# A change to a kernel

A Trainium2 kernel in Tile for eight cores. Each change is traced through the code before it is run; then its result is given, and at the end why.

## The inputs

From the reference program:

~~~python
D_MODEL = 1024
BATCH = 1
SEQ = 1024
DEPTH = 1
MEM_LEN = 256
POOL_WIDTH = 512
POOL_GROUPS = 4
POOL_GROUP_DIM = POOL_WIDTH // POOL_GROUPS
POOL_WINDOWS = (2, 4, 8, 16)
MEM_HEADS = 4
MEM_HEAD_DIM = 128
MEM_WIDTH = MEM_HEADS * MEM_HEAD_DIM
RWKV_HEAD_DIM = 64
RWKV_WIDTH = D_MODEL
RWKV_HEADS = RWKV_WIDTH // RWKV_HEAD_DIM
DECAY_LORA = 64
ICLR_LORA = 64
VRES_LORA = 32
GATE_LORA = 128
RWKV_COLS = 3 * RWKV_WIDTH + DECAY_LORA + ICLR_LORA + GATE_LORA
N_BRANCH = 3
OFF_Q = POOL_WIDTH
OFF_RWKV = OFF_Q + MEM_WIDTH
OFF_GATE = OFF_RWKV + RWKV_COLS
IN_COLS = OFF_GATE + N_BRANCH * D_MODEL
D_FF = 2816
CONV_WIDTH = 3
NORM_EPS = 1e-6
LNX_EPS = 64e-5
L2_EPS = 1e-12
kernel_name = "hybrid_pool_rwkv7_memxattn_convffn"
~~~

## The kernel

This version passes the check below. Parts that the changes do not touch are left out, as marked.

~~~python
import concourse.bass as bass
import concourse.tile as tile
from concourse import mybir
from concourse.kernels.custom_comms.mesh import tile_mesh_allgather_device, tile_mesh_alltoall_device
BF = mybir.dt.bfloat16
F32 = mybir.dt.float32
I32 = mybir.dt.int32
U8 = mybir.dt.uint8
AL = mybir.AluOpType
AF = mybir.ActivationFunctionType
AX = mybir.AxisListType
S = 1024
D = 1024
OFF_Q = 512
OFF_R = 1024
OFF_G = 4352
DFF = 2816
CDEC = 0.6065306597126334
ALL = [list(range(8))]
# ... lines 20 to 36 left out
def kernel(tc: tile.TileContext, ins: dict, outs: list) -> None:
    nc = tc.nc
    mm = nc.tensor.matmul
    V = nc.vector
    A = nc.scalar
    G = nc.gpsimd
    cst = tc.alloc_tile_pool(name="cst", bufs=1)
    mnp = tc.alloc_tile_pool(name="mnp", bufs=1)
    pd = tc.alloc_tile_pool(name="pd", bufs=2, space=bass.MemoryType.PSUM)
    psm = tc.alloc_tile_pool(name="psm", bufs=2, space=bass.MemoryType.PSUM)
    pg = tc.alloc_tile_pool(name="pg", bufs=2, space=bass.MemoryType.PSUM)
    OFFS = dict(hA=0, hB=9216, wr=18432, wl=30720, wq=49472, wp=57664, mem=65856, wkv=69952)
    o_ = 34816
    for n_, sz in (("kva", 4096), ("vm", 2048), ("pr", 2048), ("prT", 2048), ("qT", 1024), ("kvo", 512), ("mn", 2048)):
        OFFS[n_] = o_
        o_ += sz
    assert o_ <= 49472
    o_ = 72000
    for n_, sz in (("mT", 4096), ("hp", 2368), ("zp", 2368), ("ic", 2080), ("s2", 2368), ("s4", 1792), ("pool_t", 1056)):
        OFFS[n_] = o_
        o_ += sz
# ... lines 58 to 64 stand in the diff
    SL = [sb0 + i * 2080 for i in range(13)]
    nb = SL[12] + 2080
    for n_, sz in (("AR", 4096), ("Bt", 2048), ("ke", 2048), ("Kt", 2048), ("GT", 2048), ("Arb", 2048), ("Aak", 2048), ("Ark", 2048),
                   ("X0", 2048), ("XT0", 2048), ("MT", 2048), ("RP", 2048), ("TPa", 2048), ("TPb", 2048),
                   ("vtok", 2048), ("btok", 2048), ("ktok", 2048), ("SS", 2176), ("wdec", 256), ("wgu", 256), ("WC", 64)):
        OFFS[n_] = nb
        nb += sz
    RE = nb
# ... lines 73 to 79 stand in the diff
    for n_, sz in (("tgs", 6272), ("tgr", 6272), ("m0", 2112)):
        OFFS[n_] = o_
# ... lines 82 to 91 stand in the diff
    assert o_ <= 65856
    OFFS["ofl"] = OFFS["mg"]
    OFFS["ob"] = OFFS["og"]
    o_ = TG
    for n_, sz in (("act", 5632), ("c0", 3072), ("c1", 3072), ("d0", 1024)):
        OFFS[n_] = o_
        o_ += sz
    OFFS["d1"] = o_
    o_ += 1024
    def T(name, shape, dt, off=None, **kw):
        return mnp.tile(list(shape), dt, name=name, offset=OFFS[name] if off is None else off, **kw)
# ... lines 103 to 108 left out
    def side(name, shape=(128, 512), dt=F32, tag=None):
        if tag is None:
            if split[0]:
                tag = "g"
            else:
                turn[0] ^= 1
                tag = "gt"[turn[0]]
        return pg.tile(list(shape), dt, name=name, tag=tag, bufs=1)
# ... lines 117 to 127 stand in the diff
    prA = cst.tile([9, 128], BF, name="prA")
    prD = cst.tile([79, 128], BF, name="prD")
    prB = cst.tile([88, 128], BF, name="prB")
    prC = cst.tile([47, 128], BF, name="prC")
    wdec = T("wdec", [128, 128], BF)
# ... lines 133 to 190 stand in the diff
    for p in range(2):
        G.iota(rowi[p * 64:p * 64 + 64, :], pattern=[[0, 64]], base=0, channel_multiplier=1)
# ... lines 193 to 198 left out
    V.scalar_tensor_tensor(cblk[:], bones[:], -1.0 / 64, ident[:], AL.mult, AL.add)
    hone = cst.tile([128, 2], BF, name="hone")
    G.memset(hone[:], 0.0)
    G.memset(hone[0:64, 0:1], 1.0)
# ... lines 203 to 210 stand in the diff
    V.tensor_tensor(xori[:], rowi[:], coli[:], AL.bitwise_xor)
    m_up = cst.tile([128, 64], U8, name="m_up")
# ... lines 213 to 217 left out
    lowf = T("lowf", [128, 64], F32, RB + 768)
# ... lines 219 to 245 left out
    halfneg = cst.tile([128, 1], F32, name="halfneg")
# ... lines 247 to 260 left out
    steps = []
    late = []
    cur = [None]
    def flush():
        while late:
            late.pop(0)()
    def fill(n=1):
# ... lines 268 to 279 left out
    def whole(n=1):
        flush()
        for _ in range(n):
            if cur[0] is None and not steps:
                return
            g_ = cur[0] or steps.pop(0)()
            cur[0] = None
            for _ in g_:
                pass
            flush()
# ... lines 290 to 293 left out
    def keepwarm(n, name):
        d_ = one(name)
        for _ in range(n):
            mm(d_[:], zer[:, 0:128], zer[:], start=True, stop=True)
    junk = cst.tile([128, 1024], BF, name="junk")
    ss = cst.tile([128, 16], F32, name="ss")
    rsx = cst.tile([128, 16], F32, name="rsx")
    prm = cst.tile([128, 88], F32, name="prm")
    prg = cst.tile([128, 8], F32, name="prg")
    warm = cst.tile([128, 4], F32, name="warm")
    def table(func):
        A.activation(warm[:, 0:1], onesb[:, 0:1], func)
# ... lines 306 to 311 stand in the diff
    hown = cst.tile([128, 8, 128], BF, name="hown")
    hA = T("hA", [128, 9, 4, 128], BF)
    hB = T("hB", [128, 9, 4, 128], BF)
    hk = lambda k: (hA if k < 4 else hB)
    G.memset(hA[:, 0, :, 110:128], 0.0)
    G.memset(hB[:, 0, :, 110:128], 0.0)
    ic = T("ic", [128, 4, 130], F32)
    tio = cst.tile([128, 130], F32, name="tio")
    G.iota(tio[:], pattern=[[1, 130]], base=-1, channel_multiplier=0, allow_small_or_imprecise_dtypes=True)
    ptab = cst.tile([128, 8], F32, name="ptab")
    G.iota(ptab[:], pattern=[[128, 8]], base=0, channel_multiplier=0, allow_small_or_imprecise_dtypes=True)
    pcol = cst.tile([128, 2], F32, name="pcol")
# ... lines 324 to 327 left out
    sg65 = T("sg65", [128, 16, 65], F32)
    G.memset(sg65[:, :, 0:1], 0.0)
    lz = T("lz", [128, 8, 256], BF)
    lzo = cst.tile([128, 256], BF, name="lzo")
# ... lines 332 to 336 left out
    with tc.collective(replica_groups=ALL, shared_outs=[hA8, hB8, lz[:]], sems=3) as cc:
        incs = []
        for kh in range(2):
            px = one(f"px8{kh}")
            for k in range(4):
                kq = 4 * kh + k
                mm(px[:, k * 128:(k + 1) * 128], xo[:, kq * 128:(kq + 1) * 128], dgx[:], start=True, stop=True)
            V.tensor_tensor(hown[:, 4 * kh:4 * kh + 4, :], px[:].rearrange("p (k c) -> p k c", k=4),
                            prg[:, 4 * kh:4 * kh + 4].unsqueeze(2).to_broadcast([128, 4, 128]), AL.mult)
            incs.append(cc.remote_dma_broadcast_einops((hA8, hB8)[kh], hown[:, 4 * kh:4 * kh + 4, :].rearrange("p k c -> p (k c)"),
                                                       remote_sem=cc.sems[kh], repeat="R p c -> S p R c"))
        plz = side("plz")
# ... lines 349 to 355 stand in the diff
        for sem_, inc_, t_ in zip(cc.sems, incs, (hA8, hB8, lz[:])):
            cc.wait_inc(sem_, inc_, acquire=[t_])
# ... lines 358 to 363 stand in the diff
    prd = cst.tile([128, 48], F32, name="prd")
    V.tensor_scalar(prd[:, 0:5], prm[:, 0:5], -1.0, 1.0, AL.mult, AL.add)
    V.tensor_scalar(prd[:, 5:7], prm[:, 5:7], 0.5, None, AL.mult)
    V.tensor_scalar(prd[:, 7:8], prm[:, 7:8], -1.0, None, AL.mult)
    V.tensor_scalar(prd[:, 8:9], prm[:, 8:9], 0.5, None, AL.mult)
# ... lines 369 to 404 stand in the diff
        pcv = side("pcv", (128, 1024), BF)
        nc.tensor.transpose(pcv[:, 0:88], prB[:], ident[0:88, 0:88])
        nc.tensor.transpose(pcv[:, 88:135], prC[:], ident[0:47, 0:47])
        nc.tensor.transpose(pcv[:, 136:215], prD[:], ident[0:79, 0:79])
        V.tensor_copy(prm[:, 9:88], pcv[:, 136:215])
        V.tensor_copy(cvw[:, 0:132], pcv[:, 0:132])
        V.tensor_scalar(prd[:, 24:27], pcv[:, 132:135], 0.5, None, AL.mult)
# ... lines 412 to 429 stand in the diff
    def s_gate(b_, half):
        def run():
            p_ = side(f"pgt{b_}{half}")
            for k in range(8):
                mm(p_[:], wr[:, k, 3 + b_, :], hk(k)[:, 1 + 4 * half:5 + 4 * half, k % 4, :], start=(k == 0), stop=(k == 7))
                yield
            def ev():
                A.activation(tgs[:, 4 * half:4 * half + 4, b_, 2:130], p_[:].rearrange("p (r c) -> p r c", r=4), AF.Tanh, scale=0.5, bias=prd[:, 24 + b_:25 + b_])
                if (b_, half) == (2, 1):
                    G.tensor_copy(tgs[:, 1:8, :, 0:2], tgs[:, 0:7, :, 128:130])
                    tgr = W["tgr"] = T("tgr", [128, 8, 3, 130], BF)
                    tile_mesh_alltoall_device(tc, tgr[:].rearrange("p r b c -> p r (b c)"), tgs[:].rearrange("p r b c -> p r (b c)"), replica_groups=ALL)
# ... lines 442 to 454 left out
    def s_q():
# ... lines 456 to 462 left out
    def s_vm():
# ... lines 464 to 470 left out
    def s_sc(g2):
        def run():
# ... lines 473 to 477 left out
            def ev():
                V.tensor_reduce(mx[:, 2 * g2:2 * g2 + 2], pss[:].rearrange("p (a b) -> p a b", a=2), AX.X, AL.max)
                V.tensor_scalar(mx[:, 2 * g2:2 * g2 + 2], mx[:, 2 * g2:2 * g2 + 2], -sc, None, AL.mult)
                for i in range(2):
                    hh = 2 * g2 + i
                    A.activation(pr[:, hh, :], pss[:, i * 256:(i + 1) * 256], AF.Exp, scale=sc, bias=mx[:, hh:hh + 1],
                                 accum_out=sme[:, hh:hh + 1])
                if g2 == 1:
                    V.reciprocal(sme[:], sme[:])
                    for hh in range(4):
                        V.tensor_scalar(pr[:, hh, :], pr[:, hh, :], sme[:, hh:hh + 1], None, AL.mult)
            late.append(ev)
        return run
    def s_pt():
# ... lines 492 to 497 left out
    def s_po():
# ... lines 499 to 504 left out
        def ev():
            A.activation(oT[:, :, 2:130], po[:].rearrange("p (a b) -> p a b", a=4), AF.Copy)
            G.tensor_copy(hx[:, 0:8].rearrange("p (a b) -> p a b", b=2), oT[:, :, 128:130])
            G.tensor_copy(hx[:, 8:24].rearrange("p (a b) -> p a b", b=2), xT[:, :, 128:130])
            tile_mesh_allgather_device(tc, hxr[:, 1:9, :], hx[:], "R p c -> S p R c", replica_groups=ALL)
# ... lines 510 to 518 left out
    def s_zp(g2):
        def run():
# ... lines 521 to 527 left out
            def ev():
# ... lines 529 to 541 left out
    def s_mix(g2):
        def run():
            pmx = side(f"pmx{g2}")
            for i in range(2):
                mm(pmx[:, i * 130:(i + 1) * 130], plw[:, 2 * g2 + i, :], pool_t[:, 2 * g2 + i, :], start=True, stop=True)
            yield
            def ev():
                for i in range(2):
                    g = 2 * g2 + i
                    A.activation(mix[:, g, :], pmx[:, i * 130:(i + 1) * 130], AF.Identity, scale=prm[:, 16 + g:17 + g], bias=prd[:, 12 + g:13 + g])
            late.append(ev)
        return run
    mtp = cst.tile([128, 2, 3, 130], BF, name="mtp")
    CB = [(0, 3), (3, 3), (6, 2)]
    def s_m0(c0, cn, br):
        def run():
            wt, rh = ((W["wpp"], mix), (W["wpm"], oT))[br]
# ... lines 559 to 562 left out
            for i in range(cn):
                for g in range(4):
                    mm(p_[:, i * 130:(i + 1) * 130], wt[:, g, (c0 + i) * 128:(c0 + i + 1) * 128], rh[:, g, :], start=(g == 0), stop=(g == 3))
                yield
            def ev():
                V.scalar_tensor_tensor(mtp[:, br, 0:cn, :], W["tgr"][:, c0:c0 + cn, 2 * br, :], 1.0, p_[:, 0:cn * 130].rearrange("p (a b) -> p a b", a=cn), AL.add, AL.mult)
                if br == 1:
                    G.tensor_tensor(m0[:, c0:c0 + cn, :], mtp[:, 0, 0:cn, :], mtp[:, 1, 0:cn, :], AL.add)
            late.append(ev)
        return run
    gfpost = cst.tile([128, 1024], BF, name="gfpost")
# ... lines 574 to 583 stand in the diff
        wdma(out=t[:], in_=ins["w_ffn_down"][0, 256 * j:256 * (j + 1)].rearrange("(k p) c -> p k c", p=128))
        wdw[2 * j] = t[:, 0, :]
        wdw[2 * j + 1] = t[:, 1, :]
    zps = {}
    HS = [slice(0, 512), slice(512, 1024)]
    def zmm(t, half, kh):
        if t not in zps:
            zps[t] = big(f"z{t}")
# ... lines 592 to 599 stand in the diff
    def lmix(t, z, t1):
        src = lz[:, :, t * 128:t * 128 + 128]
        z3 = z[:].rearrange("p (r c) -> p r c", r=8)
        t3 = t1[:].rearrange("p (r c) -> p r c", r=8)
        V.scalar_tensor_tensor(z3[:, :, 1:128], src[:, :, 0:127], prm[:, t:t + 1], t3[:, :, 1:128], AL.mult, AL.add)
        V.scalar_tensor_tensor(z3[:, 1:8, 0:1], src[:, 0:7, 127:128], prm[:, t:t + 1], t3[:, 1:8, 0:1], AL.mult, AL.add)
        V.tensor_copy(z[:, 0:1], t1[:, 0:1])
    def s_load(lst, last=False):
        for wn, src, n in lst:
            wt = W[wn] = T(wn, [128, n, 1024], BF)
            for i in range(n // 2):
                wdma(out=wt[:, 2 * i:2 * i + 2, :], in_=ins[src][0, 256 * i:256 * i + 256].rearrange("(k p) c -> p k c", p=128))
        if last:
# ... lines 613 to 631 stand in the diff
        y = cst.tile([128, n], F32, name=name + "y")
        t = cst.tile([128, n], F32, name=name + "t")
        yb = T(name + "b", [128, n, 64], BF)
        ops = [lambda: V.tensor_scalar(x[:], src, eps, None, AL.add),
               lambda: V.tensor_scalar(y[:].bitcast(I32), x[:].bitcast(I32), -0.5, float(0x5F3759DF), AL.mult, AL.add)]
        for _ in range(2):
# ... lines 638 to 647 left out
    def head_bcast(ps, yb, t0, n):
        for i in range(n):
            mm(ps[:, i * 128:(i + 1) * 128], yb[:, (t0 + i) * 2:(t0 + i) * 2 + 2, :].rearrange("p a b -> p (a b)"), ident[:],
               start=True, stop=True)
        return ps
    zk, zrr, zv = (T(f"zr{t}", [128, 1024], BF) for t in (2, 3, 4))
    zl = T("zr0", [128, 1024], BF)
    t1l = T("t1_0", [128, 1024], F32)
# ... lines 656 to 662 stand in the diff
    lmix_t1(0, t1l)
# ... lines 664 to 670 stand in the diff
    zmm(3, 1, 0)
    zmm(3, 0, 1)
    mix_rows(2, zk, t1k)
    tw = T("tw", [128, 1024], F32)
    ta = T("ta", [128, 1024], F32)
    cum = T("cum", [128, 16, 65], F32)
# ... lines 677 to 679 left out
    for i, sl in enumerate(HS):
# ... lines 681 to 683 left out
    def twx(i):
        sl = HS[i]
# ... lines 686 to 704 left out
    for i, sl in enumerate(HS):
        pa = side(f"pa{i}")
# ... lines 707 to 731 stand in the diff
    A.activation(Wi[:], cum[:, :, 1:65], AF.Exp, scale=CDEC)
    WC = T("WC", [128, 16], F32)
# ... lines 734 to 745 stand in the diff
    Aak = T("Aak", [128, 2, 8, 64], BF)
    Ark = T("Ark", [128, 2, 8, 64], BF)
# ... lines 748 to 774 left out
    cpX(0)
    cpG(0)
# ... lines 777 to 784 stand in the diff
    vtok = T("vtok", [128, 8, 2, 64], BF)
    AZ = T("AZ", [128, 2, 8, 2, 64], BF)
# ... lines 787 to 789 left out
    bon = T("bon", [128, 1024], BF)
    gg = T("gg", [128, 1024], BF)
    sgd = T("sgd", [128, 1024], BF)
    def tok_mm(src_of, name):
        ps = side(name, (128, 1024), BF)
        for tt in range(8):
# ... lines 796 to 805 stand in the diff
    def u_K(h, i):
        ps = side(f"gK{h}{i}")
# ... lines 808 to 812 left out
        else:
            def ev():
                A.activation(Ark[:, h], q8(ps[:]), AF.Copy)
                G.tensor_tensor(Ark[:, h], Ark[:, h], bc8(mb_upe), AL.mult)
            late.append(ev)
    def u_v(half):
        pv = side(f"pv{half}")
        for t_ in range(4):
            tt = 4 * half + t_
            mm(pv[:, t_ * 128:(t_ + 1) * 128], zv[:, tt * 128:(tt + 1) * 128], cblk[:], start=True, stop=True)
        late.append(lambda: A.activation(vtok[:, 4 * half:4 * half + 4].rearrange("p q h v -> p (q h v)"), pv[:], AF.Copy))
    def u_b():
        ps = tok_mm(lambda tt: Bt[:, 2 * tt:2 * tt + 2, :].rearrange("p c t -> p (c t)"), "ptb")
        V.tensor_copy(btok[:], ps)
    def u_k():
        ps = tok_mm(lambda tt: Kt[:, 2 * tt:2 * tt + 2, :].rearrange("p c t -> p (c t)"), "ptk")
        V.tensor_copy(ktok[:], ps)
    def u_z(h):
        pz = side(f"pz{h}")
        for q, p in units:
            mm(pz[rows(p), q * 64:(q + 1) * 64], Aak[rows(p), h, q, :], vtok[rows(p), q, h, :], start=True, stop=True)
        late.append(lambda: A.activation(AZ[:, h, :, 1, :], q8(pz[:]), AF.Copy))
# ... lines 835 to 838 left out
    def b_gate():
        A.activation(sgd[:], zg[:], AF.Tanh, scale=0.5)
        G.tensor_scalar(sgd[:], sgd[:], 0.5, 0.5, AL.mult, AL.add)
    def b_lmix():
# ... lines 843 to 845 left out
    pbs = {}
    def b_gmm(half):
        sl = HS[half]
        pgu = side(f"pgu{half}")
        mm(pgu[:], wgu[:], sgd[:, sl], start=True, stop=True)
        A.activation(gg[:, sl], pgu[:], AF.Copy)
        A.activation(ggw[:, sl], pgu[:], AF.Copy, scale=prm[:, 10:11])
    def b_bmm(half):
        pbs[half] = side(f"pb{half}")
        mm(pbs[half][:], bonr[:], rkr[:, HS[half]], start=True, stop=True)
    def b_bon(half, i):
        sl = slice(512 * half + 256 * i, 512 * half + 256 * i + 256)
        V.tensor_tensor(bon[:, sl], pbs[half][:, 256 * i:256 * i + 256], zv[:, sl], AL.mult)
    def b_bon2(qt):
        sl = slice(256 * qt, 256 * qt + 256)
        V.scalar_tensor_tensor(bon[:, sl], bon[:, sl], prm[:, 11:12], gg[:, sl], AL.add, AL.mult)
    def b_bonh(half):
        b_bmm(half)
        b_bon(half, 0)
        b_bon(half, 1)
# ... lines 866 to 875 stand in the diff
            pt = one(f"pt{k}{h}")
            for q, p in units:
# ... lines 878 to 881 left out
        flush()
        for u in midA[k]:
# ... lines 884 to 898 left out
        flush()
        for u in midB[k]:
            u()
    PQ = T("PQ", [128, 2, 8, 2, 64], BF)
    for h in range(2):
        pq = pd.tile([128, 8, 2, 64], F32, name=f"pq{h}", tag="d")
        for q, p in units:
# ... lines 906 to 913 stand in the diff
    pM = pd.tile([128, 2, 8, 64], F32, name="pM", tag="d")
    for p in range(2):
        mm(pM[:, p], ident[:], bc8(m_eq), start=True, stop=False)
    for h in range(2):
        for q, p in units:
            mm(pM[rows(h), p, q, :], PQ[rows(p), h, q, 0, :], btok[rows(p), q, h, :], start=False, stop=(q == 7))
    pN = pd.tile([128, 2, 8, 64], F32, name="pN", tag="d")
    for h in range(2):
        for q, p in units:
            mm(pN[rows(h), p, q, :], btok[rows(p), q, h, :], PQ[rows(p), h, q, 1, :], start=True, stop=False)
            mm(pN[rows(h), p, q, :], ktok[rows(p), q, h, :], vtok[rows(p), q, h, :], start=False, stop=True)
    for qh in range(2):
        qs = slice(4 * qh, 4 * qh + 4)
        A.activation(MT[:, :, qs, :], pM[:, :, qs, :], AF.Copy)
# ... lines 928 to 941 stand in the diff
        for q, p in units:
            mm(pY[rows(h), p, q, :], PQ[rows(p), h, q, 1, :], Arb[rows(p), h, q, :], start=True, stop=False)
            mm(pY[rows(h), p, q, :], vtok[rows(p), q, h, :], Ark[rows(p), h, q, :], start=False, stop=True)
        if h:
            for p in range(2):
                A.activation(Yb[:, :, p, :], pY[:, p], AF.Copy)
    yo = T("yo", [128, 8, 130], BF)
# ... lines 949 to 956 left out
    def tail_a(hf):
        sl = HS[hf]
        V.tensor_tensor(y[:, sl], pYa[hf], Yb[:, 4 * hf:4 * hf + 4].rearrange("p q a t -> p (q a t)"), AL.add)
        A.activation(ysq[:, sl], y[:, sl], AF.Square)
    def tail_b(hf):
        pvv[hf] = side(f"pvv{hf}", tag="t")
        for tt in range(4):
            mm(pvv[hf][:, tt * 2:tt * 2 + 2], ysq[:, 512 * hf + tt * 128:512 * hf + (tt + 1) * 128], hmean[:], start=True, stop=True)
    def tail_g(hf):
        sl = HS[hf]
        V.tensor_tensor(yg[:, sl], y[:, sl], ggw[:, sl], AL.mult)
    def tail_c(hf):
        pby = side(f"pby{hf}", tag="t")
        head_bcast(pby, nyb[hf], 0, 4)
        sl = HS[hf]
        V.tensor_tensor(y1[:, sl], yg[:, sl], pby[:], AL.mult)
    def tail_d(hf):
        sl = HS[hf]
        V.tensor_tensor(yo[:, 4 * hf:4 * hf + 4, 2:130], y1[:, sl].rearrange("p (r c) -> p r c", r=4),
                        bon[:, sl].rearrange("p (r c) -> p r c", r=4), AL.add)
    def t_newton():
        nyb[0], o_ = newton_ops(pvv[0][:, 0:8], 8, 64e-5, "ny0")
        nops.extend(o_)
    def n2():
# ... lines 981 to 988 stand in the diff
            pS = one(f"pS{c}")
            for h in range(2):
                mm(pS[rows(h), 0:64], MT[rows(h), p, q, :], SS[rows(h), c, :], start=True, stop=True)
            V.scalar_tensor_tensor(SS[:, c + 1, :], pS[:, 0:64], WC[:, c:c + 1], NW[:, p, q, :], AL.mult, AL.add)
        if c == 3:
            intra_y(1)
# ... lines 995 to 997 left out
        if c >= 3:
            for cc in ((1, 2, 3) if c == 3 else (c,)):
                qq, pp = divmod(cc, 2)
                for h in range(2):
                    o_ = pYa[cc // 8][rows(h), (cc % 8) * 64:(cc % 8 + 1) * 64]
                    mm(o_, SS[rows(h), cc, :], RP[rows(h), pp, qq, :], start=True, stop=False)
                    mm(o_, SS[rows(h), cc, :], AR[rows(h), 1, cc, :], start=False, stop=True)
        for u in acts.get(c, []):
# ... lines 1006 to 1026 stand in the diff
    steps += m0steps
    drain()
# ... lines 1029 to 1036 stand in the diff
        load_dn(j)
    m0, wpr, wo = W["m0"], W["wpr"], W["wo"]
    pO = [pd.tile([128, 1024], F32, name="pO", tag="d"), side("pO2", tag="t")]
# ... lines 1040 to 1073 left out
    for i in range(2):
        sl = slice(4 * i, 4 * i + 4)
# ... lines 1076 to 1085 left out
    for j in range(11):
        cv = []
        for gv in range(2):
# ... lines 1089 to 1102 left out
        for half in range(2):
            sl = slice(half * 512, half * 512 + 512)
# ... lines 1105 to 1108 left out
    for k in range(8):
        nc.tensor.transpose(px1[:, k * 128:(k + 1) * 128], x1[:, k, 2:130], ident[:])
    xrow = T("xrow", [128, 1024], BF, OFFS["x1g"])
    A.activation(xrow[:], px1[:], AF.Copy)
    A.activation(junk[:], pF[:], AF.Square, accum_out=ss[:, 11:12])
    rs3 = rstd1(ss[:, 11:12], "rs3", 1024, 1e-6)
    ofl = T("ofl", [128, 1024], F32)
# ... lines 1116 to 1122 stand in the diff
        p_.release()
~~~

## The check

Each version is built for the chip and then run in the instruction-level simulator with its race detector on. The run must end, and the outputs must be finite and agree with the reference within bounds. A version can fail by a data race, a semaphore race, a deadlock, NaN or inf, wrong values, a read of memory that it has not written, or a refusal by the build. The simulator fills memory that was never written with NaN and refuses most reads of bytes that still belong to an earlier tile. Tile gives a tile its slot at its first write; tiles of one tag take their slots in the order in which the code first writes them, while other ready work may be reordered; a deadlock over slots is found when the kernel is built.

## Change 1, to the kernel above

~~~diff
--- before.py
+++ after.py
@@ -58,7 +58,7 @@
     assert o_ <= 88384, o_
     OFFS["s8"] = OFFS["mT"]
     OFFS["s16"] = OFFS["mT"] + 1216
-    OFFS.update(wpr=0, wo=16384, wpp=49472, wpm=57664)
+    OFFS.update(wpr=49472, wo=65856, wpp=33088, wpm=41280)
     RB = 88384
     FS = [RB + i * 4160 for i in range(4)]
     sb0 = RB + 4 * 4160
@@ -73,7 +73,7 @@
     OFFS.update({"zr0": SL[0], "zr1": SL[1], "zr2": SL[2], "zr3": SL[3], "zr4": SL[4], "lor": SL[5], "sgd": SL[6],
                  "msk65": SL[7], "W65": SL[8], "Wi": SL[9], "fk": SL[10], "na": SL[11], "kk": SL[12], "sq": SL[10], "nkb": SL[8],
                  "ny0b": SL[9], "ny1b": SL[9] + 1024, "ggw": SL[5], "b1": SL[1], "rkr": SL[10], "gg": SL[11], "y": SL[12], "ysq": SL[3], "yg": FS[0], "y1": FS[0] + 2080,
-                 "bon": SL[2], "tw": FS[1], "ta": FS[0], "sg65": FS[2], "cum": FS[3], "NW": FS[2], "Yb": FS[3], "AZ": FS[0], "PQ": FS[1],
+                 "bon": SL[2], "zraw": FS[1], "tw": FS[1], "ta": FS[0], "sg65": FS[2], "cum": FS[3], "NW": FS[2], "Yb": FS[3], "AZ": FS[0], "PQ": FS[1],
                  "t1_0": FS[0], "t1_1": SL[7], "t1_2": OFFS["vtok"], "t1_3": OFFS["Arb"], "t1_4": FS[2]})
     o_ = (RE + 63) // 64 * 64
     TG = o_
@@ -82,10 +82,10 @@
         o_ += sz
     OFFS["lz"] = OFFS["tgr"] + 2304
     OFFS["yo"] = SL[0]
-    UPO = [65856, 74048, 33088, 41280] + [RB + 8192 * i for i in range(7)]
-    WDO = [RB + 7 * 8192 + 2048 * i for i in range(12)] + [2048 * i for i in range(10)]
+    UPO = [0, 8192, 16384, 24576] + [RB + 8192 * i for i in range(7)]
+    WDO = [RB + 7 * 8192 + 2048 * i for i in range(12)] + [49472 + 2048 * i for i in range(10)]
     assert WDO[11] + 2048 <= RE, (WDO[11], RE)
-    o_ = 49472
+    o_ = 33088
     for n_, sz in (("mg", 2112), ("sqo", 2112), ("og", 2112), ("x1", 2112), ("x1g", 2112), ("h2", 2112)):
         OFFS[n_] = o_
         o_ += sz
@@ -117,11 +117,12 @@
     w_in = ins["w_in"][0]
     mu = ins["mu_shift"]
     prG = cst.tile([8, 128], BF, name="prG")
-    nc.sync.dma_start(out=prG[:], in_=ins["norm_mix_pre"][0].rearrange("(r c) -> r c", c=128))
     wr = T("wr", [128, 8, 6, 128], BF)
     wl = T("wl", [128, 8, 2, 128], BF)
     xo = cst.tile([128, 1024], BF, name="xo")
     nc.sync.dma_start(out=xo[:], in_=ins["x"][0])
+    nc.sync.dma_start(out=wl[:].rearrange("p k t c -> p k (t c)"), in_=w_in[:, OFF_R + 3072:OFF_R + 3328].rearrange("(k p) c -> p k c", p=128))
+    nc.sync.dma_start(out=prG[:], in_=ins["norm_mix_pre"][0].rearrange("(r c) -> r c", c=128))
     pid_s = nc.sync.partition_id()
     def ldw(t, off):
         nc.sync.dma_start(out=wr[:, :, t, :], in_=w_in[:, bass.ds(pid_s * 128 + off, 128)].rearrange("(k p) c -> p k c", p=128))
@@ -133,58 +134,44 @@
     wgu = T("wgu", [128, 128], BF)
     rc = lambda ap: ap.rearrange("(r c) -> r c", c=128)
     dma = nc.sync.dma_start
-    dma(out=wl[:].rearrange("p k t c -> p k (t c)"), in_=w_in[:, OFF_R + 3072:OFF_R + 3328].rearrange("(k p) c -> p k c", p=128))
+    ldw(0, OFF_R + 1024)
+    dma(out=prA[2:5, :], in_=mu[0, 0:3072].rearrange("(j c) -> j c", c=1024)[:, bass.ds(pid_s * 128, 128)])
     for i, n in enumerate(["w0", "a0", "k_k", "k_a"]):
-        nc.scalar.dma_start(out=prA[5 + i:6 + i, :], in_=ins[n][:, :])
-    nc.scalar.dma_start(out=prA[0:2, :], in_=rc(mu[0, 3072:3328]))
-    ldw(0, OFF_R + 1024)
-    for j, t in ((1, 2), (0, 3), (2, 4)):
-        dma(out=prA[t:t + 1, :], in_=mu[0:1, bass.ds(pid_s * 128 + j * 1024, 128)])
-    mem = T("mem", [128, 2, 1024], BF)
-    dma(out=mem[:], in_=ins["mem"][0].rearrange("(t p) c -> p t c", p=128))
+        dma(out=prA[5 + i:6 + i, :], in_=ins[n][:, :])
+    dma(out=prA[0:2, :], in_=rc(mu[0, 3072:3328]))
     dma(out=wdec[0:64, :], in_=ins["w_up_decay"][0])
     dma(out=wdec[64:128, :], in_=ins["w_up_a"][0])
-    dma(out=prD[11:19, :], in_=rc(ins["mem_norm"]))
-    dma(out=prC[44:47, :], in_=ins["gate_b"][0])
-    ldw(1, OFF_R)
     dma(out=prD[0:1, :], in_=ins["r_k"].rearrange("a h n -> a (h n)"))
     dma(out=prD[1:2, :], in_=ins["ln_x_w"][:, :])
     dma(out=prD[2:3, :], in_=ins["ln_x_b"][:, :])
     dma(out=prD[3:7, :], in_=rc(ins["pool_b"][0]))
     dma(out=prD[7:11, :], in_=rc(ins["pool_scale"][0]))
+    dma(out=prD[11:19, :], in_=rc(ins["mem_norm"]))
     dma(out=prD[19:27, :], in_=rc(ins["norm_mix_post"][0]))
     dma(out=prD[27:35, :], in_=rc(ins["norm_ffn_pre"][0]))
     dma(out=prD[35:79, :], in_=rc(ins["conv_b"][0]))
     dma(out=prB[:], in_=ins["conv_w"][0, 0:2, :].rearrange("j (r c) -> (j r) c", c=128))
     dma(out=prC[0:44, :], in_=rc(ins["conv_w"][0, 2, :]))
+    dma(out=prC[44:47, :], in_=ins["gate_b"][0])
     dma(out=wgu[:], in_=ins["w_up_g"][0])
-    ldw(2, OFF_R + 2048)
     chain = []
-    def wdma(out, in_):
+    SYNC = mybir.DependencyInfo(mybir.DependencyClass.Sync, mybir.DependencyReason.DATA)
+    def wdma(out, in_, after=None):
         i_ = nc.sync.dma_start(out=out, in_=in_)
+        if after is not None:
+            tc.add_manual_dep(i_.ins, after.ins.name, SYNC, reason="keep this load behind an exchange")
         if len(chain) >= 3:
-            tc.add_manual_dep(i_.ins, chain[-3].ins.name, mybir.DependencyInfo(mybir.DependencyClass.Sync, mybir.DependencyReason.DATA),
+            tc.add_manual_dep(i_.ins, chain[-3].ins.name, SYNC,
                               reason="bound the loads in flight ahead of an exchange")
         chain.append(i_)
-    wkv = T("wkv", [128, 8, 128], BF)
-    wdma(out=wkv[:], in_=ins["w_mem_kv"][0].rearrange("(k p) c -> p k c", p=128))
-    wq = T("wq", [128, 8, 512], BF)
-    wp = T("wp", [128, 8, 512], BF)
-    def ldg(b_):
-        wdma(out=wr[:, :, 3 + b_, :], in_=w_in[:, bass.ds(pid_s * 128 + (OFF_G + 1024 * b_), 128)].rearrange("(k p) c -> p k c", p=128))
-    for b_ in range(3):
-        ldg(b_)
-    for t_, o_ in ((wq, OFF_Q), (wp, 0)):
-        for i in range(2):
-            wdma(out=t_[:, 4 * i:4 * i + 4], in_=w_in[512 * i:512 * i + 512, o_:o_ + 512].rearrange("(k p) c -> p k c", p=128))
-    plw = cst.tile([128, 4, 128], BF, name="plw")
-    wdma(out=plw[:], in_=ins["pool_w"][0].rearrange("g c d -> c g d"))
     ET = mybir.EngineType
     msched = tc.manual_schedule(engines={ET.PE, ET.DVE, ET.Activation, ET.Pool})
     msched.__enter__()
     ident = cst.tile([128, 128], BF, name="ident")
     onesb = cst.tile([128, 128], BF, name="onesb")
     G.memset(onesb[:], 1.0)
+    zer = cst.tile([128, 512], BF, name="zer")
+    G.memset(zer[:], 0.0)
     G.affine_select(out=ident[:], in_=onesb[:], pattern=[[-1, 128]], compare_op=AL.is_equal, fill=0.0, base=0, channel_multiplier=1)
     rowi = T("rowi", [128, 64], I32, RB + 0)
     coli = T("coli", [128, 64], I32, RB + 256)
@@ -203,8 +190,6 @@
     G.memset(hone[64:128, 1:2], 1.0)
     hmean = cst.tile([128, 2], BF, name="hmean")
     V.tensor_scalar(hmean[:], hone[:], 1.0 / 64, None, AL.mult)
-    zer = cst.tile([128, 512], BF, name="zer")
-    G.memset(zer[:], 0.0)
     epst = cst.tile([128, 1], F32, name="epst")
     G.memset(epst[:], 1e-6)
     xori = T("xori", [128, 64], I32, RB + 512)
@@ -306,6 +291,7 @@
     table(AF.Abs_reciprocal_sqrt)
     A.activation(junk[:], xo[:], AF.Square, accum_out=ss[:, 8:9])
     A.activation(rsx[:, 8:9], ss[:, 8:9], AF.Abs_reciprocal_sqrt, scale=1.0 / 1024, bias=epst[:])
+    keepwarm(7, "wu0")
     pG = side("pG", (128, 1024), BF)
     nc.tensor.transpose(pG[:, 0:8], prG[:], ident[0:8, 0:8])
     V.tensor_copy(prg[:], pG[:, 0:8])
@@ -349,7 +335,7 @@
         for t in range(2):
             for k in range(8):
                 mm(plz[:, t * 128:(t + 1) * 128], wl[:, k, t, :], hown[:, k, :], start=(k == 0), stop=(k == 7))
-        A.activation(lzo[:], plz[:, 0:256], AF.Copy)
+        lzc = A.activation(lzo[:], plz[:, 0:256], AF.Copy)
         G.memset(msk65[:], 1.0)
         G.memset(msk65[:, :, 0:1], 0.0)
         incs.append(cc.remote_dma_broadcast_einops(lz[:], lzo[:], remote_sem=cc.sems[2], repeat="R p c -> S p R c"))
@@ -358,6 +344,24 @@
     TP += [idfill(f"TP{k}", OFFS["TPa" if k % 2 else "TPb"]) for k in range(1, 3)]
     for g in range(4):
         G.memset(ic[:, g, 17:130], 1.0 / (2 << g))
+    for t_, o_ in ((1, OFF_R), (2, OFF_R + 2048)):
+        wdma(out=wr[:, :, t_, :], in_=w_in[:, bass.ds(pid_s * 128 + o_, 128)].rearrange("(k p) c -> p k c", p=128), after=lzc)
+    def ldg(b_):
+        wdma(out=wr[:, :, 3 + b_, :], in_=w_in[:, bass.ds(pid_s * 128 + (OFF_G + 1024 * b_), 128)].rearrange("(k p) c -> p k c", p=128))
+    wq = T("wq", [128, 8, 512], BF)
+    wp = T("wp", [128, 8, 512], BF)
+    ldg(0)
+    mem = T("mem", [128, 2, 1024], BF)
+    wdma(out=mem[:], in_=ins["mem"][0].rearrange("(t p) c -> p t c", p=128))
+    ldg(1)
+    for t_, o_ in ((wq, OFF_Q), (wp, 0)):
+        for i in range(2):
+            wdma(out=t_[:, 4 * i:4 * i + 4], in_=w_in[512 * i:512 * i + 512, o_:o_ + 512].rearrange("(k p) c -> p k c", p=128))
+    wkv = T("wkv", [128, 8, 128], BF)
+    wdma(out=wkv[:], in_=ins["w_mem_kv"][0].rearrange("(k p) c -> p k c", p=128))
+    plw = cst.tile([128, 4, 128], BF, name="plw")
+    wdma(out=plw[:], in_=ins["pool_w"][0].rearrange("g c d -> c g d"))
+    ldg(2)
     pA = side("pA", (128, 1024), BF)
     nc.tensor.transpose(pA[:, 0:9], prA[:], ident[0:9, 0:9])
     V.tensor_copy(prm[:, 0:9], pA[:, 0:9])
@@ -369,36 +373,13 @@
     V.tensor_scalar(prd[:, 9:10], prm[:, 8:9], -0.5, 1.0, AL.mult, AL.add)
     mT = T("mT", [128, 8, 256], BF)
     dmt = [T(f"dm{t}", [128, 128], BF, OFFS["mn"] + 256 * t) for t in range(2)]
-    for t in range(2):
-        A.activation(junk[:], mem[:, t, :], AF.Square, accum_out=ss[:, 9 + t:10 + t])
-    A.activation(rsx[:, 9:11], ss[:, 9:11], AF.Abs_reciprocal_sqrt, scale=1.0 / 1024, bias=epst[:])
     hp = T("hp", [128, 8, 146], BF)
     V.tensor_copy(hp[:, :, 18:146], hown[:])
-    for t in range(2):
-        V.tensor_scalar(dmt[t][:], ident[:], rsx[:, 9 + t:10 + t], None, AL.mult)
     xT = cst.tile([128, 8, 130], BF, name="xT")
     pxo = side("pxo", (128, 1024), BF)
     for k in range(8):
         nc.tensor.transpose(pxo[:, k * 128:(k + 1) * 128], xo[:, k * 128:(k + 1) * 128], ident[:])
     V.tensor_copy(xT[:, :, 2:130], pxo[:].rearrange("p (k c) -> p k c", k=8))
-    for t in range(2):
-        for kh in range(2):
-            pm = side(f"pm{t}{kh}")
-            for k in range(4):
-                kq = 4 * kh + k
-                mm(pm[:, k * 128:(k + 1) * 128], mem[:, t, kq * 128:(kq + 1) * 128], dmt[t][:], start=True, stop=True)
-            mo_ = mT[:, 4 * kh:4 * kh + 4, t * 128:(t + 1) * 128]
-            if kh:
-                V.tensor_copy(mo_, pm[:].rearrange("p (k c) -> p k c", k=4))
-            else:
-                A.activation(mo_, pm[:].rearrange("p (k c) -> p k c", k=4), AF.Copy)
-    pid_v = nc.vector.partition_id()
-    V.tensor_copy(pcol[:, 0:1], ptab[:, bass.ds(pid_v, 1)])
-    V.tensor_scalar(pcol[:, 1:2], pcol[:, 0:1], 1.0, None, AL.min)
-    for g in range(4):
-        V.tensor_scalar(ic[:, g, 0:17], tio[:, 0:17], pcol[:, 0:1], float(2 << g), AL.add, AL.min)
-    V.tensor_scalar(ic[:, :, 0:17], ic[:, :, 0:17], 1.0, None, AL.max)
-    V.reciprocal(ic[:, :, 0:17], ic[:, :, 0:17])
     cvw = cst.tile([128, 136], F32, name="cvw")
     bonr = cst.tile([128, 128], BF, name="bonr")
     def late_params():
@@ -412,18 +393,48 @@
         V.tensor_tensor(prd[:, 12:16], prm[:, 12:16], prm[:, 16:20], AL.mult)
         V.tensor_scalar(prd[:, 16:24], prm[:, 28:36], 0.5, None, AL.mult)
         V.tensor_scalar(bonr[:], bones[:], prm[:, 9:10], None, AL.mult)
+    pid_v = nc.vector.partition_id()
+    V.tensor_copy(pcol[:, 0:1], ptab[:, bass.ds(pid_v, 1)])
+    V.tensor_scalar(pcol[:, 1:2], pcol[:, 0:1], 1.0, None, AL.min)
+    for g in range(4):
+        V.tensor_scalar(ic[:, g, 0:17], tio[:, 0:17], pcol[:, 0:1], float(2 << g), AL.add, AL.min)
+    V.tensor_scalar(ic[:, :, 0:17], ic[:, :, 0:17], 1.0, None, AL.max)
+    V.reciprocal(ic[:, :, 0:17], ic[:, :, 0:17])
+    late_params()
     kvo = T("kvo", [128, 256], BF)
     kva = T("kva", [128, 8, 256], BF)
-    def s_kv():
+    def s_kv0():
+        for t in range(2):
+            A.activation(junk[:], mem[:, t, :], AF.Square, accum_out=ss[:, 9 + t:10 + t])
+        rm = cst.tile([128, 2], F32, name="rm")
+        G.tensor_scalar(rm[:], ss[:, 9:11], 1.0 / 1024, 1e-6, AL.mult, AL.add)
+        G.tensor_tensor(rm[:], rm[:], halfneg[:].to_broadcast([128, 2]), AL.pow)
+        for t in range(2):
+            V.tensor_scalar(dmt[t][:], ident[:], rm[:, t:t + 1], None, AL.mult)
+        return
+        yield
+    def s_kv1():
+        for t in range(2):
+            for kh in range(2):
+                pm = side(f"pm{t}{kh}")
+                for k in range(4):
+                    kq = 4 * kh + k
+                    mm(pm[:, k * 128:(k + 1) * 128], mem[:, t, kq * 128:(kq + 1) * 128], dmt[t][:], start=True, stop=True)
+                mo_ = mT[:, 4 * kh:4 * kh + 4, t * 128:(t + 1) * 128]
+                if kh:
+                    V.tensor_copy(mo_, pm[:].rearrange("p (k c) -> p k c", k=4))
+                else:
+                    A.activation(mo_, pm[:].rearrange("p (k c) -> p k c", k=4), AF.Copy)
+        return
+        yield
+    def s_kv2():
         pkv = side("pkv")
         for k in range(8):
             mm(pkv[:, 0:256], wkv[:, k, :], mT[:, k, :], start=(k == 0), stop=(k == 7))
-            if k % 2:
-                yield
-        def ev():
-            A.activation(kvo[:], pkv[:, 0:256], AF.Copy)
-            tile_mesh_allgather_device(tc, kva[:], kvo[:], "R p c -> S p R c", replica_groups=ALL)
-        late.append(ev)
+        A.activation(kvo[:], pkv[:, 0:256], AF.Copy)
+        tile_mesh_allgather_device(tc, kva[:], kvo[:], "R p c -> S p R c", replica_groups=ALL)
+        return
+        yield
     tgs = T("tgs", [128, 8, 3, 130], BF)
     W = {}
     G.memset(tgs[:, 0, :, 0:2], 0.0)
@@ -574,10 +585,10 @@
     upw = [None] * 11
     wdw = [None] * 22
     wup = ins["w_ffn_up"][0]
-    def load_up(j):
+    def load_up(j, after=None):
         t = T(f"up{j}", [128, 8, 2, 256], BF, UPO[j])
         for gv in range(2):
-            wdma(out=t[:, :, gv, :], in_=wup[:, gv * DFF + j * 256:gv * DFF + (j + 1) * 256].rearrange("(k p) c -> p k c", p=128))
+            wdma(out=t[:, :, gv, :], in_=wup[:, gv * DFF + j * 256:gv * DFF + (j + 1) * 256].rearrange("(k p) c -> p k c", p=128), after=after)
         upw[j] = t
     def load_dn(j):
         t = T(f"dn{j}", [128, 2, 1024], BF, WDO[2 * j])
@@ -592,8 +603,9 @@
         for k in range(4 * kh, 4 * kh + 4):
             mm(zps[t][:, half * 512:(half + 1) * 512], wr[:, k, t - 2, :], hk(k)[:, 1 + 4 * half:5 + 4 * half, k % 4, :],
                start=(k == 0), stop=(k == 7))
+    PM = {2: 3, 3: 2}
     def mix_rows(t, z, t1):
-        V.scalar_tensor_tensor(z[:, 1:1024], zps[t][:, 0:1023], prm[:, t:t + 1], t1[:, 1:1024], AL.mult, AL.add)
+        V.scalar_tensor_tensor(z[:, 1:1024], zps[t][:, 0:1023], prm[:, PM[t]:PM[t] + 1], t1[:, 1:1024], AL.mult, AL.add)
         V.tensor_copy(z[:, 0:1], t1[:, 0:1])
     def lmix_t1(t, t1):
         A.activation(t1[:].rearrange("p (r c) -> p r c", r=8), lz[:, :, t * 128:t * 128 + 128], AF.Copy, scale=prd[:, t:t + 1])
@@ -613,19 +625,7 @@
             wdma(out=gfpost[:], in_=ins["norm_ffn_post"][0:1, :].to_broadcast([128, 1024]))
         return
         yield
-    def s_loadA():
-        return s_load((("wpp", "w_proj_pool", 4), ("wpm", "w_proj_mem", 4)))
-    def s_loadB():
-        return s_load((("wpr", "w_proj_rwkv", 8), ("wo", "w_o", 8)), True)
-    def s_load1(js):
-        def run():
-            for j in js:
-                load_up(j)
-            return
-            yield
-        return run
-    steps += [s_gate(0, 0), s_kv, s_gate(0, 1), s_gate(1, 0), s_gate(1, 1), s_gate(2, 0), s_gate(2, 1), s_loadB,
-              s_q, s_zp(0), s_vm, s_sc(0), s_sc(1), s_zp(1), s_loadA, s_pt, s_po, s_mix(0), s_mix(1), s_load1((0, 1, 2, 3))]
+    steps += [s_gate(0, 0), s_gate(0, 1)]
     m0steps = [s_m0(c0, cn, br) for c0, cn in CB for br in range(2)]
     def newton_ops(src, n, eps, name):
         x = cst.tile([128, n], F32, name=name + "x")
@@ -656,7 +656,7 @@
     t1k = T("t1_2", [128, 1024], F32)
     t1r = T("t1_3", [128, 1024], F32)
     table(AF.Tanh)
-    keepwarm(6, "wu0")
+    keepwarm(3, "wu1")
     zmm(2, 0, 0)
     zmm(2, 1, 0)
     zmm(3, 0, 0)
@@ -664,7 +664,7 @@
     lmix(0, zl, t1l)
     zmm(2, 0, 1)
     zmm(2, 1, 1)
-    A.activation(t1k[:], zps[2][:], AF.Copy, scale=prd[:, 2:3])
+    A.activation(t1k[:], zps[2][:], AF.Copy, scale=prd[:, 3:4])
     lor = T("lor", [128, 1024], BF)
     A.activation(lor[0:64, :], zl[0:64, :], AF.Tanh)
     G.tensor_copy(lor[64:128, :], zl[64:128, :])
@@ -707,25 +707,11 @@
         mm(pa[:], wdec[64:128, :], lor[64:128, sl], start=True, stop=True)
         A.activation(ta[:, sl], pa[:], AF.Tanh, scale=0.5, bias=prd[:, 6:7])
     G.tensor_scalar(na[:], ta[:], -0.5, -0.5, AL.mult, AL.add)
-    A.activation(t1r[:], zps[3][:], AF.Copy, scale=prd[:, 3:4])
-    late_params()
-    V.tensor_copy(hp[:, 0:4, 0:18], hA[:, bass.ds(pid_v, 1), :, 110:128].rearrange("p o k c -> p (o k) c"))
-    V.tensor_copy(hp[:, 4:8, 0:18], hB[:, bass.ds(pid_v, 1), :, 110:128].rearrange("p o k c -> p (o k) c"))
+    A.activation(t1r[:], zps[3][:], AF.Copy, scale=prd[:, 2:3])
     mix_rows(3, zrr, t1r)
-    whole(1)
+    for _ in steps.pop(0)():
+        pass
     pbk = [head_bcast(one(f"pbk{i}"), nkb, 4 * i, 4) for i in range(2)]
-    z4 = []
-    t1v = T("t1_4", [128, 1024], F32)
-    for half in range(2):
-        z_ = side(f"z4{half}")
-        for k in range(8):
-            mm(z_[:], wr[:, k, 2, :], hk(k)[:, 1 + 4 * half:5 + 4 * half, k % 4, :], start=(k == 0), stop=(k == 7))
-        z4.append(z_)
-    kk = T("kk", [128, 1024], BF)
-    fk = T("fk", [128, 1024], BF)
-    V.tensor_scalar(fk[:], ta[:], prd[:, 8:9], prd[:, 9:10], AL.mult, AL.add)
-    for i, sl in enumerate(HS):
-        V.scalar_tensor_tensor(kk[:, sl], zk[:, sl], prd[:, 7:8], pbk[i][:], AL.mult, AL.mult)
     W65 = T("W65", [128, 16, 65], BF)
     A.activation(W65[:], cum[:], AF.Exp, scale=-CDEC)
     Wi = T("Wi", [128, 16, 64], BF)
@@ -734,12 +720,26 @@
     A.activation(WC[:], cum[:, :, 64], AF.Exp, scale=-CDEC)
     AR = T("AR", [128, 2, 16, 64], BF)
     G.tensor_tensor(AR[:, 1], c16(zrr[:]), W65[:, :, 1:65], AL.mult)
+    kk = T("kk", [128, 1024], BF)
+    for i, sl in enumerate(HS):
+        V.scalar_tensor_tensor(kk[:, sl], zk[:, sl], prd[:, 7:8], pbk[i][:], AL.mult, AL.mult)
     b1 = T("b1", [128, 1024], BF)
     V.tensor_tensor(b1[:], kk[:], na[:], AL.mult)
     V.tensor_tensor(AR[:, 0], c16(kk[:]), W65[:, :, 0:64], AL.mult)
     Bt = T("Bt", [128, 16, 64], BF)
     V.tensor_tensor(Bt[:], c16(b1[:]), Wi[:], AL.mult)
-    G.tensor_tensor(wkv[:], wkv[:], prm[:, 20:28].unsqueeze(2).to_broadcast([128, 8, 128]), AL.mult)
+    fk = T("fk", [128, 1024], BF)
+    V.tensor_scalar(fk[:], ta[:], prd[:, 8:9], prd[:, 9:10], AL.mult, AL.add)
+    zraw = T("zraw", [128, 1024], F32)
+    t1v = T("t1_4", [128, 1024], F32)
+    for half in range(2):
+        z_ = side(f"z4{half}")
+        for k in range(8):
+            mm(z_[:], wr[:, k, 2, :], hk(k)[:, 1 + 4 * half:5 + 4 * half, k % 4, :], start=(k == 0), stop=(k == 7))
+        flush()
+        A.activation(zraw[:, HS[half]], z_[:], AF.Copy)
+        A.activation(t1v[:, HS[half]], z_[:], AF.Copy, scale=prd[:, 4:5])
+    whole(1)
     ke = T("ke", [128, 1024], BF)
     Kt = T("Kt", [128, 16, 64], BF)
     Arb = T("Arb", [128, 2, 8, 64], BF)
@@ -777,8 +777,6 @@
     cpXT(0)
     cpX(1)
     cpG(1)
-    for half in range(2):
-        A.activation(t1v[:, HS[half]], z4[half][:], AF.Copy, scale=prd[:, 4:5])
     for h in range(2):
         A.activation(Arb[:, h], gBs[h][:, :, 1, :], AF.Copy)
         G.tensor_tensor(Arb[:, h], Arb[:, h], bc8(mb_upe), AL.mult)
@@ -796,10 +794,8 @@
             nc.tensor.transpose(ps[:, tt * 128:(tt + 1) * 128], src_of(tt), ident[:])
         return ps[:].rearrange("p (q h t) -> p q h t", q=8, h=2)
     def u_zv():
-        V.scalar_tensor_tensor(zv[:, 1:512], z4[0][:, 0:511], prm[:, 4:5], t1v[:, 1:512], AL.mult, AL.add)
+        V.scalar_tensor_tensor(zv[:, 1:1024], zraw[:, 0:1023], prm[:, 4:5], t1v[:, 1:1024], AL.mult, AL.add)
         V.tensor_copy(zv[:, 0:1], t1v[:, 0:1])
-        V.scalar_tensor_tensor(zv[:, 512:513], z4[0][:, 511:512], prm[:, 4:5], t1v[:, 512:513], AL.mult, AL.add)
-        V.scalar_tensor_tensor(zv[:, 513:1024], z4[1][:, 0:511], prm[:, 4:5], t1v[:, 513:1024], AL.mult, AL.add)
     def u_A():
         ps = tok_mm(lambda tt: AR[:, 0, 2 * tt:2 * tt + 2, :].rearrange("p c t -> p (c t)"), "psA")
         late.append(lambda: [A.activation(AZ[:, h, :, 0, :], ps[:, :, h, :], AF.Copy) for h in range(2)])
@@ -866,10 +862,27 @@
     def u_ke():
         V.tensor_tensor(ke[:], zk[:], fk[:], AL.mult)
         V.tensor_tensor(Kt[:], c16(ke[:]), Wi[:], AL.mult)
-    midA = {1: [u_zv], 2: [u_A], 3: [lambda: u_v(0)], 4: [u_b], 5: [u_k]}
-    midB = {1: [u_ke, lambda: whole(1)], 2: [lambda: u_K(0, 0), lambda: u_K(1, 0), lambda: whole(1)], 3: [b_lmix, lambda: u_v(1), b_gate, lambda: whole(1)],
-            4: [lambda: u_z(0), lambda: u_z(1), flush, lambda: b_gmm(0), lambda: b_gmm(1), lambda: whole(1)],
-            5: [lambda: u_K(0, 1), lambda: u_K(1, 1), flush, lambda: b_bonh(0), lambda: whole(1)]}
+    def run(*fs):
+        flush()
+        for f in fs:
+            for _ in f():
+                pass
+            flush()
+    def u_hp():
+        G.tensor_tensor(wkv[:], wkv[:], prm[:, 20:28].unsqueeze(2).to_broadcast([128, 8, 128]), AL.mult)
+        V.tensor_copy(hp[:, 0:4, 0:18], hA[:, bass.ds(pid_v, 1), :, 110:128].rearrange("p o k c -> p (o k) c"))
+        V.tensor_copy(hp[:, 4:8, 0:18], hB[:, bass.ds(pid_v, 1), :, 110:128].rearrange("p o k c -> p (o k) c"))
+    def load(*lst):
+        for wn, src, n in lst:
+            wt = W[wn] = T(wn, [128, n, 1024], BF)
+            for i in range(n // 2):
+                wdma(out=wt[:, 2 * i:2 * i + 2, :], in_=ins[src][0, 256 * i:256 * i + 256].rearrange("(k p) c -> p k c", p=128))
+    midA = {1: [], 2: [u_A], 3: [lambda: u_v(0)], 4: [u_b], 5: [u_k]}
+    midB = {1: [u_ke, u_zv, u_hp, lambda: run(s_kv0, s_q)],
+            2: [lambda: u_K(0, 0), lambda: u_K(1, 0), lambda: run(s_kv1, s_kv2)],
+            3: [lambda: u_v(1), b_lmix, b_gate, lambda: run(s_zp(0), s_zp(1)), lambda: load(("wpr", "w_proj_rwkv", 8))],
+            4: [lambda: u_z(0), lambda: u_z(1), flush, lambda: run(s_vm, s_sc(0), s_sc(1))],
+            5: [lambda: u_K(0, 1), lambda: u_K(1, 1), lambda: run(s_mix(0), s_mix(1)), lambda: load(("wo", "w_o", 8)), lambda: b_gmm(0), lambda: b_gmm(1)]}
     for k in range(1, 6):
         mk = hu(mlev[k][:], k, 0).unsqueeze(1).to_broadcast([128, 8, 32 >> k, 1 << k])
         for h in range(2):
@@ -906,8 +919,7 @@
             mm(pq[rows(p), q, :, :], XT[rows(p), h, q, :], AZ[rows(p), h, q, :, :], start=True, stop=True)
         V.tensor_copy(PQ[:, h, :, 0, :], pq[:, :, 0, :])
         A.activation(PQ[:, h, :, 1, :], pq[:, :, 1, :], AF.Copy)
-    b_bonh(1)
-    whole(1)
+    run(s_pt)
     MT = T("MT", [128, 2, 8, 64], BF)
     NW = T("NW", [128, 2, 8, 64], F32)
     WCv = WC[:].rearrange("p (q a) -> p a q", a=2)
@@ -928,14 +940,18 @@
         V.tensor_tensor(NW[:, :, qs, :], pN[:, :, qs, :], WCv[:, :, qs].unsqueeze(3).to_broadcast([128, 2, 4, 64]), AL.mult)
     SS = T("SS", [128, 17, 64], BF)
     V.tensor_copy(SS[:, 1, :], NW[:, 0, 0, :])
+    run(s_gate(1, 0))
     pR = pd.tile([128, 2, 8, 64], F32, name="pR", tag="d")
     for h in range(2):
         for q, p in units:
             mm(pR[rows(h), p, q, :], PQ[rows(p), h, q, 0, :], Arb[rows(p), h, q, :], start=True, stop=True)
     RP = T("RP", [128, 2, 8, 64], BF)
     A.activation(RP[:], pR[:], AF.Copy)
-    flush()
+    run(s_po)
+    load(("wpp", "w_proj_pool", 4), ("wpm", "w_proj_mem", 4))
+    wdma(out=gfpost[:], in_=ins["norm_ffn_post"][0:1, :].to_broadcast([128, 1024]))
     split[0] = True
+    steps += [s_gate(1, 1), s_gate(2, 0), s_gate(2, 1)]
     pY = pd.tile([128, 2, 8, 64], F32, name="pY", tag="d")
     Yb = T("Yb", [128, 8, 2, 64], F32)
     def intra_y(h):
@@ -981,8 +997,13 @@
         for _ in range(2):
             if nops:
                 nops.pop(0)()
-    acts = {1: [lambda: intra_y(0)], 4: [lambda: b_bon2(0)], 5: [lambda: b_bon2(1)], 6: [lambda: b_bon2(2)], 7: [lambda: b_bon2(3)], 8: [lambda: tail_a(0)],
-            9: [lambda: tail_b(0), lambda: tail_g(0)], 10: [t_newton, n2], 11: [n2], 12: [n2], 13: [n2, n2], 14: [lambda: tail_c(0), lambda: tail_d(0)]}
+    def early_up():
+        for j in range(2):
+            load_up(j)
+    acts = {1: [lambda: intra_y(0)], 2: [lambda: b_bmm(0), lambda: b_bon(0, 0)], 3: [lambda: b_bon(0, 1)], 4: [lambda: b_bmm(1), lambda: b_bon(1, 0)],
+            5: [lambda: b_bon(1, 1)], 6: [lambda: b_bon2(0)], 7: [lambda: b_bon2(1)], 8: [lambda: tail_a(0)],
+            9: [lambda: tail_b(0), lambda: tail_g(0)], 10: [t_newton, n2, n2], 11: [n2, lambda: b_bon2(2)], 12: [n2, lambda: b_bon2(3)], 13: [n2],
+            14: [lambda: tail_c(0), lambda: tail_d(0), early_up, lambda: table(AF.Abs_reciprocal_sqrt)]}
     for c in range(1, 16):
         q, p = divmod(c, 2)
         if c < 15:
@@ -1006,21 +1027,18 @@
             u()
         fill(2)
     tail_a(1)
-    table(AF.Abs_reciprocal_sqrt)
     tail_g(1)
     tail_b(1)
     eln = cst.tile([128, 1], F32, name="eln")
     G.memset(eln[:], 64e-5)
     nyb[1] = T("ny1b", [128, 8, 64], BF)
     A.activation(nyb[1][:], pvv[1][:, 0:8].unsqueeze(2).to_broadcast([128, 8, 64]), AF.Abs_reciprocal_sqrt, bias=eln[:])
-    fill(3)
     tail_c(1)
     tail_d(1)
     G.memset(yo[:, 0, 0:2], 0.0)
-    G.tensor_copy(yo[:, 1:8, 0:2], yo[:, 0:7, 128:130])
+    yoc = G.tensor_copy(yo[:, 1:8, 0:2], yo[:, 0:7, 128:130])
     yrecv = cst.tile([128, 8, 130], BF, name="yrecv")
     tile_mesh_alltoall_device(tc, yrecv[:], yo[:], replica_groups=ALL)
-    whole(1)
     split[0] = False
     drain()
     s_halo()
@@ -1029,8 +1047,8 @@
     table(AF.Abs_reciprocal_sqrt)
     msched.__exit__(None, None, None)
     for j in range(11):
-        if j >= 4:
-            load_up(j)
+        if j >= 2:
+            load_up(j, yoc if j == 2 else None)
         if j >= 5:
             load_dn(j - 5)
     for j in range(6, 11):
@@ -1116,7 +1134,7 @@
     ob = T("ob", [128, 1024], BF)
     V.scalar_tensor_tensor(ofl[:], pF[:], rs3[:], gfpost[:], AL.mult, AL.mult)
     V.tensor_tensor(ob[:], ofl[:], xrow[:], AL.add)
-    oall = T("oall", [128, 8, 1024], BF, 33088)
+    oall = T("oall", [128, 8, 1024], BF, 0)
     tile_mesh_allgather_device(tc, oall[:], ob[:], "R p c -> S p R c", replica_groups=ALL)
     nc.sync.dma_start(out=outs[0][0].rearrange("(r p) c -> p r c", p=128), in_=oall[:])
     for p_ in (pg, psm, pd, mnp, cst):
~~~

### Trace

1. The diff, hunk by hunk.
 - Offsets: wpr 49472, wo 65856, wpp 33088, wpm 41280; new zraw at FS[1]; UPO 0..32768; late WDO from 49472; mg group from 33088.
 - Input loads reordered; wdma gains `after`; zer moved up; prA rows reordered.
 - keepwarm(7); `lzc` named; wr 1/2 loads held behind lzc, then gates, mem, wq, wp, wkv, plw.
 - mem norm moves into s_kv0/1/2 with GpSimd pow; late_params earlier.
 - load_up takes `after`; PM swaps mix columns 2 and 3; prd columns likewise.
 - z4 copied to zraw and t1v; u_zv reads zraw.
 - midB uses run(...) and load(...); s_pt, gate(1,0) and s_po run between PQ and split.
 - Gates (1,1), (2,0), (2,1) join steps after split; acts gains b_bmm/b_bon, b_bon2 moves, early_up at c=14.
 - Tail: yoc named; up loads from j=2; oall at 0.

2. zer. keepwarm reads `zer[:]`. `G.memset(zer[:], 0.0)` now stands right after the onesb memset, before the first keepwarm, so its bytes are written first.

3. prA rows. `mu[0, 0:3072].rearrange("(j c) -> j c", c=1024)` fills rows 2,3,4 with j=0,1,2. Formerly j=1 went to row 2, j=0 to row 3, j=2 to row 4. Does each reader follow? `PM = {2: 3, 3: 2}` sends zk (t=2, j=1) to column 3 and zrr to column 2. `t1k` scales by prd[:, 3:4] and `t1r` by prd[:, 2:3]. Column 4 is v in both. The values agree.

4. New GpSimd operands. `rm` is [128,2] F32 in SBUF, ss is SBUF, halfneg is an SBUF tile broadcast; no PSUM operand. The arithmetic is (ss/1024+1e-6)^halfneg, written before dmt reads it. The line that fills halfneg is left out. Closed as far as printed.

5. z4 path. z_ is an F32 [128,512] bank. Two ScalarE copies fill zraw and t1v by halves; u_zv reads zraw[:, 0:1023] and t1v[:, 1:1024] once over 1024 columns, and column 0 comes from t1v. zraw shares FS[1] with tw (earlier) and PQ (later); its last read is u_zv in midB[1], before PQ. t1v at FS[2] precedes NW. The element at column 512 now uses zraw 511, the same value as z4[0] 511.

6. wpr is 8·1024·2 = 16384 bytes, 49472..65856, over wq and wp. s_q runs in midB[1], s_zp in midB[3], and the wpr load follows them. wo is 65856..82240, over mem, wkv, mT, hp, zp and part of ic; their last users, in s_kv1, s_kv2 and s_zp, run before load(wo) in midB[5]. wpp/wpm, 33088..49472, lie over the tail of wl and kva..mn; s_po runs first. mg..h2 end at 33088+6·2112 = 45760, over weights that m0steps finish with. dn6..dn10 take 49472..69952, over wpr and part of wo, the same relation as the former 0..20480. No earlier reader stays behind these loads in the code, apart from dn, whose loads wait for the old tiles' accessors.

7. up0/up1 at c=14 cover 0..16384, that is hA and part of hB, which the gate matmuls read. Three gates have 24 matmuls. If fill(2) advances two generator steps, c=1..13 give 26 steps. With a closing step per gate the count to the last matmul is 9+9+8 = 26, so all reads are coded before early_up. The count closes exactly.

8. That count shows that gates are open partway through the scan. Which PSUM slots do they hold? The tag rule in `side`: with `split[0]` true and no tag given, `tag = "g"`, and `pg.tile(..., tag=tag, bufs=1)`. So one slot exists for all untagged side tiles after `split[0] = True`. The tail's tiles pass tag="t" explicitly (pvv, pby). s_gate uses `p_ = side(f"pgt{b_}{half}")` with no tag: "g".

9. Now the new acts. b_bmm is unchanged: `pbs[half] = side(f"pb{half}")`, no tag. Formerly it ran from midB[5] (b_bonh(0)) and before split (b_bonh(1)), with whole steps around it. Now it runs at c=2 and c=4, after split, so its tag is "g" too.

10. Trips by hand. Before the loop: run(...) has flushed, steps = [gate(1,1), gate(2,0), gate(2,1)], cur empty.
 - c=1: intra_y(0), then fill(2). Generator gate(1,1) takes p_ in "g" at its first matmul; matmuls k=0 and k=1 are issued.
 - c=2: the scan's pS, then b_bmm(0). Its first write to pb0 needs the only "g" slot. That slot belongs to pgt11, which is freed only after its evacuation `A.activation(tgs...)`. The evacuation is put in `late` after k=7.
 - c=2's fill(2) then issues k=2 and k=3 of gate(1,1), behind b_bmm(0) in the code.
 - c=4, a middle trip, repeats the shape: b_bmm(1) would come after k=5 of the same gate, with k=6 and k=7 behind it.
 - c=13, the last fill before early_up, is never reached.

11. Could anything break the cycle? Could PE issue k=2..7 ahead of the pb0 matmul? `msched = tc.manual_schedule(engines={ET.PE, ET.DVE, ET.Activation, ET.Pool})` covers PE and is exited only after the drain, so PE keeps the written order; the Trainium skill also states that MATMULs start and complete in program order, with only LDWEIGHTS pulled ahead. Could b_bmm flush the gate? A flush runs only entries already in `late`, and gate(1,1)'s ev is not yet there at c=2. Could fill run whole generators? Its lines 268 to 279 are left out; but `whole` takes `g_ = cur[0] or steps.pop(0)()`, so cur keeps half-run generators, and fill is what leaves them. Could two banks exist under "g"? bufs=1 is passed on each tile. Nothing printed breaks it: pb0 waits for pgt11's release, the release waits for k=7, and k=7 stands behind pb0 on PE.

12. Remaining places. b_bon2 at 6, 7, 11, 12 follows the bon writes and gg in midB[5]. yoc orders up2 behind the yo halo copy; yoc depends on no later load, so the three-deep wdma chain shows no cycle. table(Abs_reciprocal_sqrt) at c=14 precedes its later use.

13. Weighing: values, overlays and parameters hold in the printed lines. The single-slot "g" conflict between an open gate and b_bmm(0) at c=2 lies on every schedule and needs only fill to advance by steps. The build's slot allocation is expected to find the cycle, before any simulation. The doubt left is in the unprinted fill.

Verdict before the run: it deadlocks (chance of passing: 12 in 100).

### Result

The version deadlocked.

~~~text
concourse.bass_interp.DeadlockException: Deadlock detected!
Tile pb0_1802 (needed by I-1803, InstMatmult from kernel.py::851) is waiting for a slot of tag 'g' of pool 'pg' (bufs=1); all of that tag's slots are held by pgt11_1795.
Tile up0_2017 (needed by I-2018, InstDMACopy from kernel.py::160) is waiting for a slot of tag 'offset=0 bytes=8192 bufs=1 align_bytes=32' of pool 'mnp' (bufs=1); live tiles on the bytes of that tag's free slots: hA_244.
Tile up1_2020 (needed by I-2021, InstDMACopy from kernel.py::160) is waiting for a slot of tag 'offset=8192 bytes=8192 bufs=1 align_bytes=32' of pool 'mnp' (bufs=1); live tiles on the bytes of that tag's free slots: hA_244, hB_245.
If the tiles on a line above must be live at the same time, raise bufs= for their tag or give some of them another tag.
If tiles on the same bytes must be live at the same time, give one of them other bytes, for example with offset= or a larger ring window.
Core 0, ins I-1804, InstTensorTensor from kernel.py::854 deadlocked waiting for instruction I-1803, InstMatmult from kernel.py::851 to complete in instruction I-1804
Core 0, ins I-1805, InstMatmult from kernel.py::445 deadlocked waiting for instruction I-1803, InstMatmult from kernel.py::851 to start in instruction I-1805
Core 0, ins I-1806, InstMatmult from kernel.py::445 deadlocked waiting for instruction I-1805, InstMatmult from kernel.py::445 to start in instruction I-1806
Core 0, ins I-1808, InstMatmult from kernel.py::1012 deadlocked waiting for instruction I-1806, InstMatmult from kernel.py::445 to start in instruction I-1808
Core 0, ins I-1809, InstMatmult from kernel.py::1012 deadlocked waiting for instruction I-1808, InstMatmult from kernel.py::1012 to start in instruction I-1809
Core 0, ins I-1810, InstTensorScalarPtr from kernel.py::1013 deadlocked waiting for instruction I-1809, InstMatmult from kernel.py::1012 to complete in instruction I-1810
[cut]
~~~

## Trying a fix

Steps 8 to 11 found this: pb0_1802 is b_bmm(0)'s tile, pgt11_1795 the open gate's, and I-1805 is a gate matmul behind I-1803. up0 and up1 wait downstream on hA_244 and hB_245. Both halves need a slot no open gate holds; "t" is idle until pvv0.

~~~diff
--- before.py
+++ after.py
@@ -848,5 +848,5 @@
         A.activation(ggw[:, sl], pgu[:], AF.Copy, scale=prm[:, 10:11])
     def b_bmm(half):
-        pbs[half] = side(f"pb{half}")
+        pbs[half] = side(f"pb{half}", tag="t")
         mm(pbs[half][:], bonr[:], rkr[:, HS[half]], start=True, stop=True)
     def b_bon(half, i):
~~~

Both pb tiles now take "t". pb0 is last read at c=3, pb1 is written at c=4 and last read at c=5, and pvv0 comes at c=9, so one slot serves all three. Tiles from before the split were flushed. The tile size and PSUM total stay the same. The risk is a left-out user of "t", or a hidden fault in the early up loads or the moved parameter and overlay lines, which this build never reached. Chance of passing: 77 in 100.

The patched version passed the check.

The pass confirms that "t" is free for both halves and that the early loads build; the patched version was not run on a chip. The patch cures the fault, and the open gates and the early loads stay. The forecast's "which this build never reached" is wrong: the moved parameter lines come before c=2, and the message lists up0_2017, so the early loads were already traced. No single hunk was tested alone.

## Why change 1 failed

The deciding rule is in `side`: once `split[0]` is True, each untagged tile shares the one slot of "g", which returns only when its holder has been evacuated. In the passing kernel before the change, `b_bonh` ran before the split, and in the printed lines no gate was left half done across it, since each `whole(1)` runs one step to its end and seven such calls before the split cover all six gates.

The build stops while the instructions are being ordered, so no program exists and nothing reaches a chip.

The trace in hindsight. Steps 8 to 11 decided it. Step 10's remark that the last fill before early_up "is never reached" holds for the ordering on PE, which stopped at c=2. It does not hold for the tracing of the code: the message lists up0_2017, which only `early_up` at c=14 writes, so the code was traced past c=13.

`fill` is left out, and steps 7 and 10 guessed two generator steps per call. The result supports that: two gate matmuls, I-1805 and I-1806, stand between pb0 and the pS of c=3. Step 7's count of 26 stays conditional on how `fill` counts a finished generator, but the patched version passed with the same loads.

To carry over. When a change moves a PSUM user into a loop that also advances a half-run generator, work out which tag each tile gets at that point, and whether a one-slot tag is held by an accumulation whose remaining matmuls come later on the same ordered queue.
